# A change to a kernel

A Trainium2 kernel in raw Bass. Each change is traced through the code before it is run; then its result is given, and at the end why.

## The inputs

From the reference program:

~~~python
D_MODEL = 1024
BATCH = 1
SEQ = 256
DEPTH = 1
HEAD_DIM = 64
SB_HEADS = 8
DIL_GROUPS = ((128, 1), (512, 4), (2048, 16))
DIL_HEADS_PER_GROUP = 4
N_DIL_GROUPS = len(DIL_GROUPS)
DIL_HEADS = DIL_HEADS_PER_GROUP * N_DIL_GROUPS
SB_WIDTH = SB_HEADS * HEAD_DIM
DIL_WIDTH = DIL_HEADS * HEAD_DIM
DIL_OUT_WIDTH = DIL_HEADS_PER_GROUP * HEAD_DIM
IN_COLS = 3 * SB_WIDTH + 3 * DIL_WIDTH + 2 * D_MODEL
Q_BLOCK = 128
ROPE_THETA = 10000.0
PEER_HEADS = 8
PEER_NKEYS = 128
PEER_EXPERTS = PEER_NKEYS * PEER_NKEYS
PEER_QDIM = 256
PEER_HALF = PEER_QDIM // 2
PEER_TOPK = 16
PEER_TOKEN_CHUNK = 128
N_MOD = 6
EPS = 1e-6
PLE_DIM = 256
SGU_CHUNK = 128
SGU_GROUPS = 8
SGU_WIDTH = D_MODEL
SGU_GROUP_DIM = SGU_WIDTH // SGU_GROUPS
ATT_HEADS = 16
ATT_WIDTH = ATT_HEADS * HEAD_DIM
MOBA_BLOCK = 256
MOBA_TOPK = 3
Q_CHUNK = 64
REL_BUCKETS = 32
REL_MAX_DIST = 1024
D_FF = 4 * D_MODEL
SPLITS = (SGU_WIDTH, SGU_WIDTH, ATT_WIDTH, ATT_WIDTH, ATT_WIDTH, D_MODEL, D_MODEL)
def setup_inputs(seed=0):
    out = dict(first_inputs(seed))
    for name, value in second_inputs(seed + 1).items():
        if name != "x":
            out[name + "_2"] = value
    return out
def setup_inputs(seed=0):
    import zlib
    import numpy as np
    out = dict(_drawn_inputs(seed))
    spreads = {}
    factors = {'b_ada': 5.446,
     'g_mix': 8.0,
     'g_ffn': 6.124,
     'ln_v_g_2': 4.943,
     'ln_v_b_2': 8.0,
     'norm_ple_g_2': 26.278}
    for name, (base, spread) in spreads.items():
        noise = np.random.default_rng([zlib.crc32(name.encode()), seed]).standard_normal(out[name].shape)
        drawn = base * np.exp(spread * noise) if base else spread * noise
        out[name] = __import__('jax').numpy.asarray(drawn.astype(out[name].dtype))
    for name, factor in factors.items():
        out[name] = (out[name] * factor).astype(out[name].dtype)
    return out
~~~

## The kernel

This version passes the check below. Parts that the changes do not touch are left out, as marked.

~~~python
from contextlib import ExitStack
import numpy as np
import concourse.bass as bass
from concourse import mybir
F32 = mybir.dt.float32
U32 = mybir.dt.uint32
ALU = mybir.AluOpType
ACT = mybir.ActivationFunctionType
AX = mybir.AxisListType
P = 128
T, D = 256, 1024
TT, KC = T // P, D // P
HD = 64
SBW, DILW = 512, 768
SB_PAIRS = SBW // P
# ... lines 16 to 18 left out
NH, NK, TOPK = 8, 128, 16
NU = TT * NH
# ... lines 21 to 24 left out
EPS = 1e-6
SCALE = HD ** -0.5
GELU_A, GELU_C = 0.044715, float(np.sqrt(2.0 / np.pi))
# ... lines 28 to 35 stand in the diff
BANKS = ("M0", "M1", "SA", "S0", "S1", "T0", "T1", "OT")
VECTORS = ("c", "g_mix", "g_ffn", "g_final", "norm_mix_g_2", "norm_ffn_g_2", "norm_ple_g_2", "norm_final_g_2")
FIRST = [(s, j) for lo in (0, 2) for j in (lo, lo + 1) for s in ("sq", "sk")]
FIRST += [("sv", j) for j in range(SB_PAIRS)]
FIRST += [(s, x) for x in range(6) for s in ("dq", "dk")]
FIRST += [("dv", j) for j in range(6)]
FIRST += [(s, c) for c in range(KC) for s in ("ga", "gb")]
FIRST += [("br0", c) for c in range(KC)]
FIRST += [("out0", c) for c in range(KC)]
FIRST += [("lsv", j) for j in range(SB_PAIRS)] + [("q0", half) for half in (0, 1)]
FIRST += [("ldv", j) for j in range(4)] + [("q1", half) for half in (0, 1)]
FIRST += [("lga", 0), ("lgb", 0)]
GROUPS = [("v0", 4), ("v1", 4), ("bq0", 4), ("bk0", 4), ("bq1", 4), ("bk1", 4), ("va0", 4), ("va1", 4), ("u0", 4), ("u1", 4),
          ("ga0", 4), ("ga1", 4), ("gb0", 4), ("gb1", 4), ("plp", 2), ("wo0", 4), ("wo1", 4)]
# ... lines 50 to 67 stand in the diff
    ROW.append((by, rows[by]))
    rows[by] += 1
def late_gates(phase):
    return [(("lga", "lgb")[n % 2], n // 2) for n in range(4 * (phase + 1), 4 * (phase + 2))]
SHARED = len(FIRST)
for phase in range(-1, NH - 1):
    u = phase + 3
    if phase in (3, 4):
        what = "br1" if phase == 3 else "out1"
        FIRST += [(what, c) for c in range(3)] + [(f"q{u}", 0), (what, 3), (f"q{u}", 1)] + [(what, c) for c in range(4, KC)]
    elif phase < 3:
        FIRST += late_gates(phase)[2 if phase < 0 else 0:2] + [(f"q{u}", 0), (f"q{u}", 1)] + late_gates(phase)[2:]
    else:
        FIRST += [(f"q{u}", 0), (f"q{u}", 1)]
TURNS = 0
for n in range(LEAD + QUARTERS):
    if n >= LEAD:
        FIRST.append(("w0", n - LEAD))
    if has_turn(n):
        if TURNS // TOPK + NH + 2 < NU and TURNS % TOPK in (5, 7):
            FIRST.append((f"q{TURNS // TOPK + NH + 2}", TURNS % TOPK // 7))
        TURNS += 1
assert TURNS == NH * TOPK + 1
ALONE = len(FIRST)
FIRST += [("w1", n) for n in range(QUARTERS)]
KEPT = {("q8", half): ("q7", half) for half in (0, 1)}
SLOT, BEFORE = {}, {}
loads, held = [0] * RING, [None] * RING
order = list(range(RING))
for n, name in enumerate(FIRST):
    if n == SHARED:
        order = list(range(VR, RING))
    elif n == ALONE:
        order += list(range(VR))
    if name in KEPT:
        SLOT[name] = SLOT[KEPT[name]]
        order.append(SLOT[name][0])
        continue
    s = order.pop(0)
    if name not in KEPT.values():
        order.append(s)
    loads[s] += 1
    SLOT[name] = (s, 16 * loads[s])
    BEFORE[name] = held[s]
    held[s] = name
(X3_SQ, X3_ROOT, R3, X4_SQ, X4_ROOT, R4, R4H, LN_PART, _, LN_SUM, LN_NEG, LN_SQ, LN_ROOT, LN_INV, X5_SQ, _, X5_SUM, R5,
 X6_SQ, _, X6_SUM, X6_ROOT, R6, R6H, X7_SQ, _, _, X7_SUM, X7_ROOT, R7) = range(30)
LAST = ((("ple0", 0, 512), ("ple1", 512, 1024)), (("ple0", 0, 512), ("ple1", 512, 768), ("ple1b", 768, 1024)))
class Steps:
    def __init__(self, sem):
        self.sem, self.n, self.reg, self.per, self.at = sem, 0, None, 0, 0
    def tick(self):
        self.n += 1
        return self.sem
    def now(self):
        return self.n if self.reg is None else self.reg * self.per + self.n
    def enter(self, reg, per):
        self.reg, self.per, self.at = reg, per, self.n
# ... lines 126 to 128 left out
def build(nc, A, K, out):
    with ExitStack() as ctx:
        def sb(name, shape, dt=F32):
            return ctx.enter_context(nc.sbuf_tensor(name, shape, dt))
        def sem(name):
            return ctx.enter_context(nc.semaphore(name))
# ... lines 135 to 140 left out
        tmp = sb("tmp", [P, KC, T])
        merged = sb("merged", [P, KC, T])
# ... lines 143 to 159 left out
        def carve(*shape, dt=F32):
# ... lines 161 to 164 left out
            if dt is not F32:
# ... lines 166 to 173 left out
        qs, ks = carve(SB_PAIRS, T), carve(SB_PAIRS, T)
# ... lines 175 to 177 left out
        vd = carve(TT, DILW)
        osb, odl = carve(SB_PAIRS, T), carve(DIL_HP, T)
# ... lines 180 to 190 left out
        raw = tmp[:, 0:4, :].rearrange("p (a s) t -> p a s t", s=2)
        rope_a, rope_b = tmp[:, 4:6, :], tmp[:, 6:8, :]
        at_rows = carved[0]
        own_rows = carve(OWN, 2 * D)
        h_rows0 = carve(D)
# ... lines 196 to 217 left out
        dil_neg_max, dil_sum, dil_rcp = carve(2), carve(2), carve(2)
        sub = arena[:, at_gate:at_gate + 3 * 2 * NK].rearrange("p (a b n) -> p a b n", a=3, b=2)
        squares = tmp[:, 0:4, :].rearrange("p a t -> p (a t)").rearrange("p (c t) -> p c t", t=P)
# ... lines 221 to 226 stand in the diff
        at_attention, at_second = at_rows, at_gate + 3 * 2 * NK
        carved[0] = at_second
        x_tok = carve(TT, D)
        gt2_row = carve(D)
        rel0 = carve(AH, P)
        vec_a, vec_b = carve(D), carve(D)
        h_a, h_b = carve(KC, P), carve(KC, P)
        sgu_v, sgu_u = carve(D), carve(D)
        v_att = carve(TT, D)
# ... lines 236 to 252 left out
        z2 = merged[:, 0:2, :].rearrange("p a t -> p (a t)")
        sq2 = merged[:, 2:4, :].rearrange("p a t -> p (a t)")
        sguT = tmp[:, 0:4, :].rearrange("p a t -> p (a t)").rearrange("p (c t) -> p c t", t=P)
# ... lines 256 to 266 left out
        done = {b: sem(f"done_{b}") for b in BANKS}
        free = {b: sem(f"free_{b}") for b in BANKS}
# ... lines 269 to 271 left out
        tile_in = [sem(f"tile_in{s}") for s in range(RING)]
        vec_in, ident_in, x_in, key_in, const_in, const2_in = (
            sem(n) for n in ("vec_in", "ident_in", "x_in", "key_in", "const_in", "const2_in"))
        ada_in = [sem(f"ada_in{s}") for s in range(4)]
        ada_used, ada_ready, mod_ready = sem("ada_used"), sem("ada_ready"), sem("mod_ready")
        setup_done, silu_half, silu_ready = sem("setup_done"), sem("silu_half"), sem("silu_ready")
        sq_ready = sem("sq_ready")
        scaled, h_norm1, h_norm2 = sem("scaled"), sem("h_norm1"), sem("h_norm2")
        stick_z, stick_e, stick_ln, stick_sp, stick_d, stick_p = (
            sem(n) for n in ("stick_z", "stick_e", "stick_ln", "stick_sp", "stick_d", "stick_p"))
        roped_ready = sem("roped_ready")
# ... lines 283 to 289 stand in the diff
        tables_in, mask_in, sgu_ready = sem("tables_in"), sem("mask_in"), sem("sgu_ready")
        diag2_ready, vec_a_in, vec_b_in = sem("diag2_ready"), sem("vec_a_in"), sem("vec_b_in")
        x_sum, root_3, x_mid, root_4, r4_ready = (sem(n) for n in ("x_sum", "root_3", "x_mid", "root_4", "r4_ready"))
        gelu_sq, gelu_arg, gelu_th, gelu_done = (sem(n) for n in ("gelu_sq", "gelu_arg", "gelu_th", "gelu_done"))
        ln_mean, ln_root, v_normed = sem("ln_mean"), sem("ln_root"), sem("v_normed")
        soft_max, soft_exp, soft_inverse = sem("soft_max"), sem("soft_exp"), sem("soft_inverse")
        gate_th, gate_used, merged2 = sem("gate_th"), sem("gate_used"), sem("merged2")
        x_out2, x_ff2, root_6, r6_ready = sem("x_out2"), sem("x_ff2"), sem("root_6"), sem("r6_ready")
        ple_th, ple_used, x_ple, last_sq, r7_ready = (sem(n) for n in ("ple_th", "ple_used", "x_ple", "last_sq", "r7_ready"))
        sum_ready, root_7 = sem("sum_ready"), sem("root_7")
        o_gained, o_ready = sem("o_gained"), sem("o_ready")
        rel1_in = sem("rel1_in")
        out_done = sem("out_done")
        dve_step, act_step = sem("dve_step"), sem("act_step")
        def last_tanh(lo, hi):
            return z2 if hi <= 512 else sq2[:, lo - 512:hi - 512]
        block = ctx.enter_context(nc.Block())
        def tile_view(name):
            return A[name].rearrange("t p n -> p t n")
        w_in_v = tile_view("w_in")
        w_ada_v = A["w_ada"].rearrange("t p (c n) -> t p c n", c=KC)
# ... lines 311 to 316 left out
            bank, n = use[name]
            return free[bank], n + 1
# ... lines 319 to 329 stand in the diff
        def tile_tok(t):
            return slice(t * P, (t + 1) * P)
        @block.tensor
        def _(pe):
# ... lines 334 to 347 left out
            def tile(name):
                slot, landed = SLOT[name]
                pe.wait_ge(tile_in[slot], landed)
                return ring[:, slot]
# ... lines 352 to 359 left out
            def values(name, tt, tiles):
                bank = claim_m(name)
                for t in tiles:
                    tile(t)
                lo, n = SLOT[tiles[0]][0], len(tiles)
                for c in range(KC):
                    m = mm(bank[:, 0:n * P], hT[:, c, tile_tok(tt)], ring[:, lo:lo + n, c, :],
                           start=c == 0, stop=c == KC - 1)
                finish(m, name)
# ... lines 369 to 383 left out
            def stick_scores0():
                for j in range(SB_PAIRS):
# ... lines 386 to 422 left out
            def stick_out1(g):
                bank = claim("OT", ("stick1", g))
                r = head_rows(g)
                pe.wait_ge(*emptied(("lsv", 1)))
# ... lines 427 to 482 left out
            def dil_out1(i):
                bank = claim("OT", ("dilo1", i))
                pe.wait_ge(*emptied(("dvB", 1)))
                pe.wait_ge(*emptied(("ldvA", 1)))
# ... lines 487 to 497 left out
            def tile_gate(t, name):
                bank = claim_m(name)
                w = tile(name)
                for c in range(KC):
                    m = mm(bank[:, 0:P], w[:, c, :], hT[:, c, tile_tok(t)], start=c == 0, stop=c == KC - 1)
                finish(m, name)
# ... lines 504 to 557 left out
            def half_scores(half):
                name = ("sub", 0, half)
                bank = claim(("OT", "T0")[half], name)
                pe.wait_ge(*emptied(("q0", half)))
                finish(mm(bank[:, 0:NK], qT[:, half, :], keysT[:, half, :], start=True, stop=True), name)
            def accumulate(n):
                t, at = divmod(n, NH * TOPK)
                by, i = ROW[n]
                if by == "DVE":
                    return
                first, last = at == 0, at == NH * TOPK - 1
                if first:
                    claim("T0", ("y", t, 0))
                    claim("T1", ("y", t, 1))
                pe.wait_ge(diag_ready, i + 1)
                pe.wait_ge(*landed_rows(n))
                low = mm(twin[:, 0:512], dg[:, i % 8, :], down_row(n)[:, 0:512], start=first, stop=last)
                high = mm(twin[:, 512:1024], dg[:, i % 8, :], down_row(n)[:, 512:1024], start=first, stop=last)
                if last:
                    finish(low, ("y", t, 0))
                    finish(high, ("y", t, 1))
                    pe.wait_ge(*produced(("y", t, 1)))
                    pe.sem_inc(v_used, 1)
                else:
                    high.then_inc(v_used, 1)
# ... lines 583 to 643 left out
            values(("dvA", 0), 0, four)
            dil_turn0(0, 0)
            values(("dvB", 0), 0, two)
            rotate(5)
            dil_turn0(0, 1)
            values(("dvB", 1), 1, two)
            dil_out0(0)
            ada_columns(8)
            for c in range(KC):
                tile_gate(0, ("ga", c))
                tile_gate(0, ("gb", c))
# ... lines 655 to 678 left out
            for half in range(2):
                turn_rows(0, half, f"T{half}")
            stick_scores1(0)
# ... lines 682 to 689 stand in the diff
                    stick_sums1(0)
                elif at == (-1, 8):
                    stick_out1(0)
# ... lines 693 to 713 left out
                elif phase == 3 and k % 2 == 0:
                    branches(1, k // 2)
                elif phase == 4 and k % 2 == 0:
# ... lines 717 to 721 left out
                elif at in ((5, 13), (5, 14)):
                    turn_x(0, k - 13)
                elif at in ((6, 2), (6, 3)):
# ... lines 725 to 731 stand in the diff
                        query(phase + 3, (k - 5) // 2)
                    elif k == 10:
                        scores(phase + 3)
            for n in range(NH * TOPK):
# ... lines 736 to 743 stand in the diff
            def turn(t, name, sources):
                bank = claim(turned(t, turns[0]), name)
                turns[0] += 1
                for n, src in enumerate(sources):
# ... lines 748 to 763 left out
            def last_half(number):
                for name, lo, hi in LAST[1][1:]:
                    bank = claim_m((name, 1))
                    for q in range(4):
                        w = tile(("w1", number + q)).rearrange("p c n -> p (c n)").rearrange("p (c n) -> p c n", n=512)
                        for c in range(2):
                            m = mm(bank[:, 0:hi - lo], h_b[:, 2 * q + c, :], w[:, c, lo - 512:hi - 512],
# ... lines 771 to 816 left out
            def pieces(t, w, q):
# ... lines 818 to 850 left out
                elif at in ((26, 14), (26, 15)):
                    half = q - 14
                    pe.wait_ge(x_ff2, 2 * t + half + 1)
# ... lines 854 to 860 stand in the diff
                    for n in range(2):
                        step()
                    turn(0, ("x4", 0, 1), halves(x_tok[:, 0, :], 1))
                    step()
                number = 0
                for w, (name, count) in enumerate(GROUPS):
# ... lines 867 to 872 left out
                    for q in range(count):
# ... lines 874 to 890 left out
                        step()
                        pieces(t, w, q)
            places = iter(range(LEAD + QUARTERS))
            def gather_step():
                place = next(places)
                n = NH * TOPK + place
                if place < NH * TOPK:
                    beside(n // TOPK - 1, n % TOPK)
                if has_turn(place):
                    for r in due(n):
                        accumulate(r)
# ... lines 902 to 905 left out
        def last_use(name):
            what, n = name
            if what == "q7":
                return ("q8", n)
            if what == "sv":
                return ("sv", 0)
            if what == "lsv":
                return ("lsv", 1)
            if what == "dv":
                return ("dvA", 0) if n < 4 else ("dvB", 1)
            if what == "ldv":
                return ("ldvA", 1)
            return name
        @block.sync
        def _(eng):
            eng.dma_start(vecT[:, :], K["vecT"]).then_inc(vec_in, 16)
            eng.dma_start(xT[:, :, :].rearrange("p c t -> p (c t)"), A["x"]).then_inc(x_in, 16)
            for dst, n in ((tri, "tri"), (stick_neg, "stick_neg")):
                eng.dma_start(dst, K[n]).then_inc(const_in, 16)
            def source(name):
                what, n = name
# ... lines 927 to 942 left out
            def first_tiles(lo, hi):
                for name in FIRST[lo:hi]:
                    if name in KEPT:
                        continue
                    slot, _ = SLOT[name]
                    free_slot(name, slot)
                    src = source(name)
                    n = src.shape[1]
                    eng.dma_start(ring[:, slot].rearrange("p c n -> p (c n)")[:, 0:n], src).then_inc(tile_in[slot], 16)
            def free_slot(name, slot):
                held = BEFORE[name]
                if name[0] == "w1" and slot < VR and held[0] != "w1":
                    eng.wait_ge(v_used, rows["PE"])
                    eng.wait_ge(v_added, rows["DVE"])
                elif held is None:
                    return
                elif held[0] in ("w0", "w1") and isinstance(quarter_done[held], int):
                    eng.wait_ge(w_used, quarter_done[held])
                elif held[0] in ("w0", "w1"):
                    eng.wait_ge(*produced(quarter_done[held]))
                else:
                    eng.wait_ge(*produced(last_use(held)))
# ... lines 965 to 969 left out
            eng.dma_start(keysT[:, :, :].rearrange("p a b -> p (a b)"), A["peer_keys"]).then_inc(key_in, 16)
            first_tiles(12, FIRST.index(("q9", 0)))
# ... lines 972 to 974 left out
            eng.dma_start(sguT.rearrange("p a b -> p (a b)"), A["w_sgu_spatial_2"]).then_inc(mask_in, 16)
            eng.dma_start(pT[:, :, :].rearrange("p a b -> p (a b)"), A["p_2"]).then_inc(tables_in, 16)
            eng.dma_start(rel0.rearrange("p a b -> p (a b)"), A["rel0"]).then_inc(tables_in, 16)
            eng.dma_start(bsT, A["b_sgu_spatial_2"]).then_inc(tables_in, 16)
            eng.dma_start(vec_a, A["g_final"].partition_broadcast(P)).then_inc(vec_a_in, 16)
            eng.dma_start(vec_b, A["ln_v_g_2"].partition_broadcast(P)).then_inc(vec_b_in, 16)
            first_tiles(FIRST.index(("q9", 0)), ALONE - 12)
            for n in range(VR):
# ... lines 983 to 987 left out
            eng.dma_start(rel1.rearrange("p a b -> p (a b)"), A["rel1"]).then_inc(rel1_in, 16)
            first_tiles(ALONE + RING, len(FIRST))
# ... lines 990 to 992 left out
        def _(pool):
# ... lines 994 to 999 left out
            for ch in range(4, 12):
                if ch < 6:
                    pool.wait_ge(*produced(("ada", ch - 4)))
                else:
                    pool.wait_ge(ada_used, ch - 5)
# ... lines 1005 to 1019 stand in the diff
                    gather(u * TOPK + k)
        @block.scalar
        def _(act):
            st = Steps(act_step)
            F = nc.scalar.activation
            def copy(name, dst, width=T):
                act.wait_ge(*produced(name))
                F(dst, ps[use[name][0]][:, 0:width], ACT.Copy).then_inc(released(name), 1)
            def own():
                act.wait_ge(st.sem, st.now())
# ... lines 1030 to 1046 left out
            def stick_soft1(g):
                act.wait_ge(*emptied(("score1k0", g)))
                act.wait_ge(stick_z, 2 + g + 1)
                F(ez, zm, ACT.Abs).then_inc(st.tick(), 1)
                own()
                F(ez, ez, ACT.Exp, scale=-1.0).then_inc(st.tick(), 1)
                own()
                F(ez, ez, ACT.Ln, bias=ones[:, 0:1]).then_inc(stick_ln, 1)
# ... lines 1055 to 1069 left out
            def turned0(i, h):
                copy(("turn0", i, h), pt[:, h, 0:384], 384)
            def turned1(i, h):
                for part in range(2):
                    copy(("turn1", i, h, part), pt[:, h, 384 * part:384 * (part + 1)], 384)
# ... lines 1075 to 1091 left out
            def gate_expo(u):
                s = u % 2
                act.wait_ge(best_ready, u + 1)
                F(gate_w[:, s, :], best[:, s, :], ACT.Exp, bias=gate_n[:, s, :], accum_out=gate_s[:, s, :])\
                    .then_inc(gate_exp, 1)
# ... lines 1097 to 1100 left out
            def diagonal(n):
                u, k = divmod(n, TOPK)
                by, i = ROW[n]
                if by == "DVE":
                    return
                act.wait_ge(wgt_ready, n // 2 + 1)
                if i >= 8:
                    act.wait_ge(v_used, i - 7)
                F(dg[:, i % 8, :], ident[:, :], ACT.Copy, scale=wgt[:, u % 2, k:k + 1]).then_inc(diag_ready, 1)
            def gate_tile(t, s, c, name):
                act.wait_ge(*produced(name))
                F(gate[:, t * KC + c, s, :], ps[use[name][0]][:, 0:P], ACT.Tanh, scale=0.5).then_inc(released(name), 1)
# ... lines 1113 to 1117 left out
            for c in range(KC):
                F(tmp[:, c, :], xT[:, c, :], ACT.Square).then_inc(sq_ready, 1)
            act.wait_ge(*produced("norm1"))
            F(rt[:, :], ps["SA"][:, 0:T], ACT.Sqrt, bias=eps, scale=1.0 / D).then_inc(free["SA"], 1)
            act.wait_ge(scaled, 1)
            for c in range(KC):
                F(hT[:, c, :], tmp[:, c, :], ACT.Identity, bias=mod[0][:, c:c + 1], scale=gain[:, 0, c:c + 1])\
                    .then_inc(h_norm1, 1)
            def pair_take(j):
                copy(("sq", j), qs[:, j, :])
                copy(("sk", j), ks[:, j, :])
            def dil_raw(x):
                if x > 1:
                    act.wait_ge(roped_ready, x - 1)
                copy(("dq", x), raw[:, x % 2, 0, :])
                copy(("dk", x), raw[:, x % 2, 1, :])
# ... lines 1134 to 1139 left out
            copy(("sv", 0), vs[:, 0, :], SBW)
# ... lines 1141 to 1151 left out
            copy(("dvA", 0), vd[:, 0, 0:512], 512)
            turned0(0, 0)
            copy(("dvB", 0), vd[:, 0, 512:768])
            turned0(0, 1)
            copy(("dvB", 1), vd[:, 1, 512:768])
            dil_take(0, 0)
            for c in range(KC):
                for s, name in enumerate((("ga", c), ("gb", c))):
                    gate_tile(0, s, c, name)
# ... lines 1161 to 1176 left out
            for half in range(2):
                query_take(0, half)
                copy(("sub", 0, half), sub[:, 0, half, :], NK)
            for half in range(2):
                copy(("rows", 0, half), h_rows[0][:, half * 512:(half + 1) * 512], 512)
# ... lines 1182 to 1194 stand in the diff
                    stick_take(("stick1", 0), slice(0, HD), 1)
                    stick_old(1)
                elif at == (-1, 11):
                    stick_soft1(1)
# ... lines 1199 to 1230 left out
                elif phase == 4 and k % 2 == 1:
# ... lines 1232 to 1237 left out
                elif at in ((5, 10), (5, 12)):
                    half = (k - 10) // 2
                    copy(("rows", 1, half), h_rows[1][:, half * 512:(half + 1) * 512], 512)
                elif at in ((5, 14), (5, 15)):
                    copy(("xrows", 0, k - 14), x_tok[:, 0, (k - 14) * 512:(k - 13) * 512], 512)
                elif at in ((6, 3), (6, 4)):
                    copy(("xrows", 1, k - 3), x_tok[:, 1, (k - 3) * 512:(k - 2) * 512], 512)
                elif at == (6, 6):
                    for c in range(KC):
                        m = F(gt2_diag[:, c, :], ident[:, :], ACT.Copy, scale=mod[5][:, c:c + 1])
# ... lines 1248 to 1254 stand in the diff
                    if k in (6, 8):
                        query_take(phase + 3, (k - 6) // 2)
                    elif k == 11:
                        score_take(phase + 3)
# ... lines 1259 to 1274 stand in the diff
            def root(src, dst, signal, bias):
                F(col2[:, dst:dst + 1], col2[:, src:src + 1], ACT.Sqrt, bias=bias, scale=1.0 / D).then_inc(signal, 1)
            def gelu_take(name, t, n):
# ... lines 1278 to 1320 left out
            def taken(t, w, q):
# ... lines 1322 to 1343 left out
                elif at == (5, 1):
                    turned(("kT", t, 0), k2T[:, 0:4, tile_tok(t)])
                    act.wait_ge(v_normed, t + 1)
                    act.dma_start(vec_b, A["norm_final_g_2"].partition_broadcast(P)).then_inc(vec_b_in, 16)
                    if t == 0:
                        act.dma_start(vec_a, A["g_final"].partition_broadcast(P)).then_inc(vec_a_in, 16)
# ... lines 1350 to 1377 left out
                elif at == (15, 0):
                    copy(("plp0", t), half_of(ple, 0), 512)
                    copy(("plp1", t), half_of(ple, 1), 512)
# ... lines 1381 to 1419 left out
            def fourth_sum(t):
                act.wait_ge(x_mid, t + 1)
                act.dma_start(vec_a, A["ln_v_b_2"].partition_broadcast(P)).then_inc(vec_a_in, 16)
# ... lines 1423 to 1425 left out
            def ple_tanh(t, part):
                name, lo, hi = LAST[t][part]
                act.wait_ge(r6_ready, t + 1)
                act.wait_ge(*produced((name, t)))
                F(last_tanh(lo, hi), ps[use[(name, t)][0]][:, 0:hi - lo], ACT.Tanh, scale=col2[:, R6H:R6H + 1])\
# ... lines 1431 to 1433 left out
            def last_squares(t, part):
                _, lo, hi = LAST[t][part]
                act.wait_ge(x_ple, 2 * t + part + 1)
# ... lines 1437 to 1442 stand in the diff
                    fourth_sum(0)
                    for n in range(3):
                        step()
                act.wait_ge(r4_ready, t + 1)
                for w, (name, count) in enumerate(GROUPS):
                    for q in range(count):
                        taken(t, w, q)
                        step()
# ... lines 1451 to 1457 left out
                F(col2[:, X7_ROOT:X7_ROOT + 1], col2[:, X7_SQ + len(LAST[t]) - 1:X7_SQ + len(LAST[t])], ACT.Sqrt,
                  bias=col2[:, X7_SUM:X7_SUM + 1], scale=1.0 / D).then_inc(root_7, 1)
# ... lines 1460 to 1464 left out
                if t == 0:
                    act.wait_ge(o_ready, 1)
                    act.dma_start(out[0, tile_tok(t), 512:1024], half_of(o_tok, 1)).then_inc(out_done, 16)
                    act.dma_start(vec_b, A["ln_v_g_2"].partition_broadcast(P)).then_inc(vec_b_in, 16)
                else:
                    act.wait_ge(out_done, 4 * 16)
            places = iter(range(LEAD + QUARTERS))
            def gather_step():
                place = next(places)
                if has_turn(place):
                    gather_turn(NH * TOPK + place)
# ... lines 1476 to 1480 left out
        def _(dve):
            st = Steps(dve_step)
            V = nc.vector
            def own():
                dve.wait_ge(st.sem, st.now())
            def ada_chunk(ch):
                lo = BY_TENSOR[ch] * P
                a = ada_sum[:, ch % 3, lo:]
                slot = ada_slots[ch if ch < 4 else ch % 2]
# ... lines 1490 to 1492 left out
                for c in range(KC):
                    w = slot[:, c, lo:]
# ... lines 1495 to 1538 left out
            def stick_soft1(g):
                dve.wait_ge(stick_ln, 2 + g + 1)
                V.scalar_tensor_tensor(sp, zm, 0.0, ez, ALU.max, ALU.add).then_inc(stick_sp, 1)
# ... lines 1542 to 1653 left out
            def dot(n):
                u, k = divmod(n, TOPK)
                if n % (NH * TOPK) == 0:
                    for half in range(2):
                        dve.wait_ge(*emptied(("rows", u // NH, half)))
# ... lines 1659 to 1661 left out
            def gate_norm(u):
                s = u % 2
                dve.wait_ge(gate_exp, u + 1)
                V.reciprocal(gate_r[:, s, :], gate_s[:, s, :]).then_inc(st.tick(), 1)
                own()
                V.tensor_scalar(gate_w[:, s, :], gate_w[:, s, :], gate_r[:, s, :], 0.5, ALU.mult, ALU.mult)\
                    .then_inc(st.tick(), 1)
# ... lines 1669 to 1676 left out
            def weigh(n):
                s, ks = n // TOPK % 2, slice(n % TOPK - 1, n % TOPK + 1)
                dve.wait_ge(act_tanh, n // 2 + 1)
                own()
                V.scalar_tensor_tensor(wgt[:, s, ks], act_t[:, s, ks], 1.0, act_g[:, s, ks], ALU.add, ALU.mult)\
                    .then_inc(wgt_ready, 1)
# ... lines 1683 to 1692 left out
            V.tensor_tensor(tmp[:, :, :], xT[:, :, :], rstd[:, :].unsqueeze(1).broadcast_to([P, KC, T]), ALU.mult)\
# ... lines 1694 to 1747 left out
            ada_bias(11)
            route_half(0, 0)
            route_half(0, 1)
# ... lines 1751 to 1756 stand in the diff
                    stick_soft1(0)
                elif at == (-1, 5):
                    stick_less1(0)
                elif at == (-1, 9):
                    stick_mask1(1)
                elif at == (-1, 12):
                    stick_soft1(1)
# ... lines 1764 to 1781 left out
                elif phase == 3 and k % 2 == 1:
                    merge(1, k // 2)
                elif phase == 4 and k % 2 == 1:
# ... lines 1785 to 1791 stand in the diff
                u = phase + 2
                if u < NU:
                    if u == 1 and k == 0:
# ... lines 1795 to 1798 left out
                    elif k == 5:
                        route_best(u)
# ... lines 1801 to 1815 stand in the diff
                else:
                    add_own()
# ... lines 1818 to 1822 left out
            def add_row(n):
# ... lines 1824 to 1829 left out
                if i == 0:
                    dve.wait_ge(*produced((f"q{NH - 1}", 1)))
# ... lines 1832 to 1886 left out
            def ln_center(t):
# ... lines 1888 to 1890 left out
                V.tensor_scalar(c2(LN_NEG), c2(LN_SUM), -1.0 / D, None, ALU.mult).then_inc(st.tick(), 1)
# ... lines 1892 to 1960 left out
            def r5_squared(t):
# ... lines 1962 to 1964 left out
                V.tensor_scalar(c2(X5_SUM), c2(X5_SUM), 1.0 / D, EPS, ALU.mult, ALU.add).then_inc(st.tick(), 1)
# ... lines 1966 to 1975 left out
            def ple_add(t, part):
                _, lo, hi = LAST[t][part]
                th, xs = last_tanh(lo, hi), x_tok[:, t, lo:hi]
                dve.wait_ge(ple_th, 2 * t + part + 1)
                dve.wait_ge(*emptied((f"plp{lo // 512}", t)))
                V.scalar_tensor_tensor(th, th, 1.0, ple[:, lo:hi], ALU.add, ALU.mult).then_inc(st.tick(), 1)
                own()
                V.scalar_tensor_tensor(xs, th, 0.5, xs, ALU.mult, ALU.add).then_inc(x_ple, 1)
            def seventh_sum(t, part):
                dve.wait_ge(last_sq, 2 * t + part + 1)
                total = c2(X7_SUM)
                if part == 0:
                    V.tensor_scalar(total, c2(X7_SQ), 1.0 / D, EPS, ALU.mult, ALU.add).then_inc(sum_ready, 1)
                else:
                    dve.wait_ge(sum_ready, t + part)
                    V.scalar_tensor_tensor(total, c2(X7_SQ + part), 1.0 / D, total, ALU.mult, ALU.add).then_inc(sum_ready, 1)
# ... lines 1992 to 2050 left out
            def fourth_factor(t):
                dve.wait_ge(root_4, t + 1)
                V.reciprocal(c2(R4), c2(X4_ROOT)).then_inc(st.tick(), 1)
                own()
# ... lines 2055 to 2060 stand in the diff
                    normed(0)
                    for n in range(2):
                        step()
                    half_turned("x4", 0, 0, h_a, "norm_mix_g_2")
                    for n in range(2):
                        step()
                    half_turned("x4", 0, 1, h_a, "norm_mix_g_2")
                    fourth_factor(0)
                for w, (name, count) in enumerate(GROUPS):
                    for q in range(count):
                        added(t, w, q)
                        step()
# ... lines 2073 to 2075 left out
                for part in range(1, len(LAST[t])):
                    ple_add(t, part)
                    if part == len(LAST[t]) - 1:
                        _, lo, hi = LAST[t][part]
                        dve.wait_ge(x_ple, 2 * t + part + 1)
                        V.scalar_tensor_tensor(v_att[:, 1, lo:hi], x_tok[:, t, lo:hi], 1.0, x_tok[:, t, lo:hi], ALU.mult, ALU.mult,
# ... lines 2082 to 2087 left out
                dve.wait_ge(r7_ready, t + 1)
                dve.wait_ge(x_ple, 2 * t + len(LAST[t]))
                V.scalar_tensor_tensor(half_of(o_tok, 1), half_of(x_tok[:, t, :], 1), c2(R7), half_of(vec_b, 1),
# ... lines 2091 to 2097 stand in the diff
                if has_turn(place):
                    gather_turn(NH * TOPK + place)
            def no_step():
# ... lines 2101 to 2103 left out
def shape_constants():
    f = np.float32
    p, t = np.arange(P), np.arange(T)
    half = HD // 2
    inv = (f(10000.0) ** (-np.arange(half, dtype=f) / f(half))).astype(f)
    ang = (t.astype(f)[:, None] * inv[None, :]).astype(f)
    K = {"ident": np.eye(P, dtype=f), "tri": (p[:, None] >= p[None, :]).astype(f),
# ... lines 2111 to 2118 left out
    before = np.where(p[:, None] < p[None, :], 0, NEG)
# ... lines 2120 to 2140 left out
def lay_out(inputs):
# ... lines 2142 to 2147 left out
    x["norm_final_g_2"] = x["norm_final_g_2"].reshape(D)
    x["x"] = x["x"][0].reshape(T, KC, P).transpose(2, 1, 0).reshape(P, KC * T)
    x["peer_uv"] = np.concatenate([x.pop("peer_u")[0], x.pop("peer_v")[0]], 1)
    x["p_2"] = x["p_2"][0, 0].reshape(T, 2, P).transpose(2, 1, 0).reshape(P, 2 * T)
    x["peer_keys"] = x["peer_keys"][0].transpose(3, 0, 1, 2).reshape(P, 2 * NH * NK)
# ... lines 2153 to 2172 left out
def kernel(**inputs):
# ... lines 2174 to 2176 left out
    arrays, A, K = {}, {}, {}
    laid, vec = lay_out(inputs)
    for name, value in laid.items():
        arrays[f"in_{name}"] = np.ascontiguousarray(value)
        A[name] = nc.dram_tensor(f"in_{name}", arrays[f"in_{name}"].shape, F32, kind="ExternalInput").ap()
    constants = shape_constants()
    constants["vecT"] = vec
    for name, value in constants.items():
        arrays[f"const_{name}"] = np.ascontiguousarray(value)
        K[name] = nc.dram_tensor(f"const_{name}", value.shape, F32, kind="ExternalInput").ap()
# ... lines 2187 to 2190 left out
~~~

## The check

Each version is built for the chip and then run in the instruction-level simulator with its race detector on. The run must end, and the outputs must be finite and agree with the reference within bounds. A version can fail by a data race, a semaphore race, a deadlock, NaN or inf, wrong values, a read of memory that it has not written, or a refusal by the build. The simulator fills memory that was never written with NaN and refuses most reads of bytes that still belong to an earlier tile. The race detector takes semaphore waits and drains, with what follows from them, as order. Queue order serves between TensorE's matmuls and transposes, except in the row-tile case below; on another engine it does not order a compute instruction's write after an earlier compute instruction's read, whatever the distance. It also counts as data races, when nothing orders them, two engines on one PSUM bank and 32-partition quadrant, reads included; two matmuls from different row tiles of one tiling mode into one bank and quadrant; and two Pool instructions in which different Q7 cores both read or both write the same 16 partitions, the cores being counted from each operand's start partition. A wait on an engine's compute instruction covers its earlier compute instructions. Most reads of SBUF or PSUM bytes last written under another tensor's name are refused, padding included.

## Change 1, to the kernel above

~~~diff
--- before.py
+++ after.py
@@ -28,8 +28,9 @@
 NEG = -1e30
 LOWEST = -3.0e38
 RING = 12
-OWN, VR = 3, 8
-PAIRS = OWN + VR // 2
+OWN, LENT, VR = 3, 2, 8
+ROW_SLOTS = OWN + LENT + VR // 2
+EARLY = 63
 LAG = 2
 BY_TENSOR = (2, 2, 1, 1) + 8 * (0,)
 ARENA = 28964
@@ -50,18 +51,22 @@
 GROUPS += [(f"ff1{g}", 4) for g in range(8)] + [("ff20", 16), ("ff21", 16), ("ple0", 4), ("ple1", 4)]
 WINDOW = {name: w for w, (name, _) in enumerate(GROUPS)}
 QUARTERS = sum(n for _, n in GROUPS)
-LEAD = 6
+LEAD = 8
 def head_of(u):
     return u if u < NH else NU - 1 - u
 def has_turn(n):
     return n <= NH * TOPK
 def due(n):
-    t = max(0, n - 1) // (NH * TOPK) if n == NU * TOPK else n // (NH * TOPK)
-    lo, hi = t * NH * TOPK, (t + 1) * NH * TOPK
-    return [r for r in ((n - LAG,) if n < hi else range(hi - LAG, hi)) if r >= lo]
+    return [n - LAG] if LAG <= n < NU * TOPK else list(range(n - LAG, n)) if n == NU * TOPK else []
 def by_vector(n):
     u, k = divmod(n, TOPK)
     return u >= NH and (k % 4 == 3 if u < NU - 1 else k % 4 != 0 and k < 14)
+CYCLES = (0, 1, 2, 3, 4, 5, 7, 8, 6), (0, 1, 2, 5, 7, 8, 6)
+ROW_SLOT, landings = [], {s: [] for s in range(ROW_SLOTS)}
+for n in range(NU * TOPK):
+    s = CYCLES[0][n % 9] if n < EARLY else CYCLES[1][(n - EARLY) % 7]
+    ROW_SLOT.append((s, len(landings[s]) + 1, landings[s][-1] if landings[s] else None))
+    landings[s].append(n)
 ROW, rows = [], {"PE": 0, "DVE": 0}
 for n in range(NU * TOPK):
     by = "DVE" if by_vector(n) else "PE"
@@ -221,6 +226,7 @@
         tile_merged = merged[:, 0:4, :].rearrange("p a t -> p (a t)").rearrange("p (c t) -> p c t", t=P)
         h_rows = [h_rows0, merged[:, 4:8, :].rearrange("p a t -> p (a t)")]
         row_slots = [own_rows[:, n, :] for n in range(OWN)]
+        row_slots += [b[:, :, :].rearrange("p c t -> p (c t)") for b in (tmp, merged)]
         row_slots += [ring[:, n:n + 2, :, :].rearrange("p s c n -> p (s c n)") for n in range(0, VR, 2)]
         ada_slots = [arena[:, lo:lo + KC * 512].rearrange("p (c n) -> p c n", n=512)
                      for lo in (at_rows, at_rows + KC * 512, at_gate, at_dil)]
@@ -283,7 +289,7 @@
         dil_max, dil_exp, dil_inv, dil_p = sem("dil_max"), sem("dil_exp"), sem("dil_inv"), sem("dil_p")
         merged_tile, x_out1 = sem("merged_tile"), sem("x_out1")
         idx_ready, best_ready, gate_exp = sem("idx_ready"), sem("best_ready"), sem("gate_exp")
-        rows_in = [sem(f"rows_in{s}") for s in range(PAIRS)]
+        rows_in = [sem(f"rows_in{s}") for s in range(ROW_SLOTS)]
         dotted, v_used, v_added = sem("dotted"), sem("v_used"), sem("v_added")
         act_arg, act_tanh, wgt_ready, diag_ready = sem("act_arg"), sem("act_tanh"), sem("wgt_ready"), sem("diag_ready")
         w_used = sem("w_used")
@@ -319,11 +325,11 @@
         def released(name):
             return free[use[name][0]]
         def up_row(n):
-            return row_slots[n % PAIRS][:, 0:D]
+            return row_slots[ROW_SLOT[n][0]][:, 0:D]
         def down_row(n):
-            return row_slots[n % PAIRS][:, D:2 * D]
+            return row_slots[ROW_SLOT[n][0]][:, D:2 * D]
         def landed_rows(n):
-            return rows_in[n % PAIRS], 16 * (n // PAIRS + 1)
+            return rows_in[ROW_SLOT[n][0]], 16 * ROW_SLOT[n][1]
         def row_taken(n):
             by, i = ROW[n]
             return (v_added if by == "DVE" else v_used), i + 1
@@ -682,8 +688,10 @@
             for half in range(2):
                 query(1, half)
             scores(1)
+            values(("ldvA", 1), 1, [("ldv", j) for j in range(4)])
+            for name in late_gates(-1)[0:2]:
+                tile_gate(1, name)
             values(("lsv", 1), 1, [("lsv", j) for j in range(SB_PAIRS)])
-            values(("ldvA", 1), 1, [("ldv", j) for j in range(4)])
             def beside(phase, k):
                 at = (phase, k)
                 if at == (-1, 3):
@@ -725,7 +733,7 @@
                     turn_x(1, k - 2)
                 elif at in ((6, 8), (6, 9)):
                     spread_gt2(k - 8)
-                if phase < 3 and k in (1, 4, 9, 12):
+                if phase < 3 and k in ((9, 12) if phase < 0 else (1, 4, 9, 12)):
                     tile_gate(1, late_gates(phase)[(1, 4, 9, 12).index(k)])
                 if phase + 3 < NU:
                     if k in (5, 7):
@@ -736,8 +744,6 @@
                 beside(n // TOPK - 1, n % TOPK)
                 for r in due(n):
                     accumulate(r)
-            for r in range(NH * TOPK - LAG, NH * TOPK):
-                accumulate(r)
             def turned(t, n):
                 return "OT" if t == 0 else ("OT", "T0", "T1")[n % 3]
             turns = [0]
@@ -854,7 +860,7 @@
                     turn(t, ("x6", t, half), halves(x_tok[:, t, :], half))
             def second_block(t, step):
                 if t == 0:
-                    for n in range(3):
+                    for n in range(LAG + 3):
                         step()
                     pe.wait_ge(x_mid, 1)
                     turn(0, ("x4", 0, 0), halves(x_tok[:, 0, :], 0))
@@ -1005,15 +1011,16 @@
                 pool.dma_start(ada_slots[ch % 2], w_ada_v[ch]).then_inc(ada_in[ch % 2], 16)
             def gather(n):
                 u, k = divmod(n, TOPK)
-                if n >= PAIRS:
-                    pool.wait_ge(*row_taken(n - PAIRS))
-                elif n >= OWN:
-                    for slot in (2 * (n - OWN), 2 * (n - OWN) + 1):
+                s, _, held = ROW_SLOT[n]
+                if held is not None:
+                    pool.wait_ge(*row_taken(held))
+                elif s >= OWN + LENT:
+                    for slot in (2 * (s - OWN - LENT), 2 * (s - OWN - LENT) + 1):
                         name = [name for name in FIRST[:SHARED] if SLOT[name][0] == slot][-1]
                         pool.wait_ge(*produced(last_use(name)))
-                pool.indirect_dma_start(row_slots[n % PAIRS], None, A["peer_uv"],
+                pool.indirect_dma_start(row_slots[s], None, A["peer_uv"],
                                         bass.IndirectOffsetOnAxis(ap=expert[:, u % 3, k:k + 1], axis=0))\
-                    .then_inc(rows_in[n % PAIRS], 16)
+                    .then_inc(rows_in[s], 16)
             for u in range(NU):
                 pool.wait_ge(idx_ready, u + 1)
                 for k in range(TOPK):
@@ -1182,13 +1189,16 @@
             stick_old(0)
             for half in range(2):
                 query_take(1, half)
+            gate_expo(0)
             score_take(1)
+            stick_soft1(0)
+            copy(("ldvA", 1), vd[:, 1, 0:512], 512)
+            for s, (what, c) in enumerate(late_gates(-1)[0:2]):
+                gate_tile(1, s, c, (what, c))
             def beside(phase, k):
                 at = (phase, k)
-                if at == (-1, 1):
-                    stick_soft1(0)
+                if at == (-1, 4):
                     copy(("lsv", 1), vs[:, 1, :], SBW)
-                    copy(("ldvA", 1), vd[:, 1, 0:512], 512)
                 elif at == (-1, 6):
                     stick_prob1(0)
                 elif at == (-1, 9):
@@ -1248,7 +1258,7 @@
                     m.then_inc(diag2_ready, 1)
                 elif at in ((6, 9), (6, 10)):
                     copy(("gt2", k - 9), gt2_row[:, (k - 9) * 512:(k - 8) * 512], 512)
-                if phase < 3 and k in (2, 5, 10, 13):
+                if phase < 3 and k in ((10, 13) if phase < 0 else (2, 5, 10, 13)):
                     name = late_gates(phase)[(2, 5, 10, 13).index(k)]
                     gate_tile(1, ("lga", "lgb").index(name[0]), name[1], name)
                 if phase + 3 < NU:
@@ -1259,16 +1269,14 @@
             def gather_turn(n):
                 if n < NU * TOPK:
                     beside(n // TOPK - 1, n % TOPK)
-                    if n % TOPK == 0:
-                        gate_expo(n // TOPK)
+                    if n % TOPK == 12 and n // TOPK + 1 < NU:
+                        gate_expo(n // TOPK + 1)
                 for r in due(n):
                     diagonal(r)
                 if n % 2 == 1:
                     gelu_tanh(n)
             for n in range(NH * TOPK):
                 gather_turn(n)
-            for r in range(NH * TOPK - LAG, NH * TOPK):
-                diagonal(r)
             def square_sum(t, src, junk, at, done_after=None):
                 m = F(junk, src, ACT.Square, accum_out=col2[:, at:at + 1])
                 return m
@@ -1437,6 +1445,8 @@
                 square_sum(t, x_tok[:, t, lo:hi], v_att[:, 1, lo:hi], X7_SQ + part).then_inc(last_sq, 1)
             def second_block(t, step):
                 if t == 0:
+                    for n in range(LAG):
+                        step()
                     middle_sum(0)
                     for n in range(3):
                         step()
@@ -1751,6 +1761,7 @@
             route_best(0)
             route_index(0)
             stick_mask1(0)
+            gate_norm(0)
             def beside(phase, k):
                 at = (phase, k)
                 if at == (-1, 2):
@@ -1785,7 +1796,7 @@
                     out1_update(1, k // 2)
                 elif at == (5, 0):
                     tile_scale(1)
-                elif at == (7, 0):
+                elif at == (6, 13):
                     dve.wait_ge(mask_in, 2 * 16)
                     V.tensor_tensor(sguT, sguT, sgu_mask.unsqueeze(1).broadcast_to([P, KC, P]), ALU.mult)\
                         .then_inc(sgu_ready, 1)
@@ -1801,15 +1812,15 @@
                     elif k == 8:
                         route_index(u)
             def gather_turn(n):
-                if n % 2 == 0 and n % (NH * TOPK) > 0 or n == NU * TOPK:
+                if n % 2 == 0 and n > 0:
                     weigh(n - 1)
                 if n < NU * TOPK:
                     beside(n // TOPK - 1, n % TOPK)
                 for r in due(n):
                     add_row(r)
                 if n < NU * TOPK:
-                    if n % TOPK == 1:
-                        gate_norm(n // TOPK)
+                    if n % TOPK == 14 and n // TOPK + 1 < NU:
+                        gate_norm(n // TOPK + 1)
                     dot(n)
                     if n % 2 == 1:
                         activate(n)
@@ -2055,6 +2066,8 @@
                 V.tensor_scalar(c2(R4H), c2(R4), 0.5, None, ALU.mult).then_inc(r4_ready, 1)
             def second_block(t, step):
                 if t == 0:
+                    for n in range(LAG):
+                        step()
                     residual(0)
                     for n in range(2):
                         step()
@@ -2091,7 +2104,6 @@
                                        ALU.mult, ALU.mult).then_inc(o_ready, 1)
             for n in range(NH * TOPK):
                 gather_turn(n)
-            weigh(NH * TOPK - 1)
             places = iter(range(LEAD + QUARTERS))
             def gather_step():
                 place = next(places)
~~~

### Trace

1. The diff in order.
   - Constants: `LENT = 2` row slots are added, `ROW_SLOTS` = 3+2+4 = 9, `EARLY = 63`, and `LEAD` goes 6 to 8.
   - `due` now lags across the tile boundary. `CYCLES`, `ROW_SLOT` and `landings` map row to slot.
   - `row_slots` gains `tmp` and `merged`. `rows_in` has nine semaphores. `up_row`, `down_row` and `landed_rows` use the table.
   - PE: `values(("ldvA", 1), ...)`, then `tile_gate(1, name)` for two late gates, then `values(("lsv", 1), ...)`. The in-loop gates of phase -1 shrink to k = 9 and 12. The drain at the tile boundary goes, and `second_block` takes LAG more steps.
   - Pool: `gather` waits by the `held` row.
   - ACT: `gate_expo(0)`, `stick_soft1(0)`, the ldvA copy and two gates move before the loop. The lsv copy moves to (-1, 4). `gate_expo(u+1)` sits at k = 12.
   - DVE: `gate_norm(0)` goes before the loop and later ones to k = 14. The SGU mask moves to (6, 13). `weigh` runs over the boundary.

2. Row slot shapes. `tmp` and `merged` are [128, 8, 256], so "p c t -> p (c t)" gives 2048 floats, equal to 2*D. `up_row` is elements 0:1024 (chunks 0 to 3) and `down_row` is 1024:2048 (chunks 4 to 7). The shape matches `own_rows[:, n, :]`.

3. The table by hand.
   - n = 0..8 take slots 0,1,2,3,4,5,7,8,6, each with landing 1 and held None. n = 9 takes slot 0 with landing 2 and held 0.
   - n = 57 takes slot 3 and n = 58 takes slot 4; these are the last rows there. n = 62 takes slot 6. n = 63 starts the 7-cycle at slot 0, held 54. Row 69 takes slot 6, held 62.
   - The thresholds are 16 times the landing number. Each refill waits `row_taken(held)`, so one slot never has two DMAs in flight on its semaphore.

4. Does later use of `merged` meet row 58? `merge(1, 0)` stands at phase 3, k = 1, which is n = 65. `accumulate(58)` runs at n = 60. DVE's own read of chunks 0..3 by `dot(58)` precedes `activate(59)`, and `weigh(59)` at n = 60 waits `act_tanh`, which follows that work. The up half is ordered by that wait. The ACT write of `h_rows[1]` (chunks 4..7) comes at (5, 10), n = 106. By then `diagonal` has waited `v_used` at `i - 7`, well past row 58.

5. Does `sguT` over `tmp[:, 0:4]` meet row 57? Sync issues it after `first_tiles(12, FIRST.index(("q9", 0)))`, whose last loads are the out1 tiles of phase 4. The last of those wait on PE products from n >= 80. `accumulate(57)` precedes them on PE, and it waited `diag_ready`, which follows DVE's `dot(57)`. That is ordered. Any other users of `tmp` during phases -1 to 2 would be in omitted lines.

6. The reordered PE block needs ring slots. FIRST is counted:
   - sq/sk 8 entries, sv to 12, dq/dk to 24, dv to 30, ga/gb to 46, br0 to 54, out0 to 62.
   - lsv at 62..65, q0 at 66, 67, ldv at 68..71, q1 at 72, 73, then `("lga", 0)` at 74 and `("lgb", 0)` at 75. SHARED = 76.
   - None of these is in KEPT or its values, so `order` is plain round robin over 12 and the slot is the index mod 12.
   - lsv 0..3 take slots 2, 3, 4, 5. ldv takes 8..11. q1 takes 0, 1. lga 0 takes slot 2 and lgb 0 takes slot 3.

7. The gather's initial ring waits under this map. Slot 5 (ring 0, 1) waits for q1, slot 7 (ring 4, 5) for lsv 2 and 3, slot 8 (ring 6, 7) for q0, and slot 6 (ring 2, 3) for lga 0 and lgb 0. These wait on PE products only, and offset `s - OWN - LENT` matches the list of `row_slots`.

8. Can `tile_gate(1, ("lga", 0))` run before `values(("lsv", 1), ...)`? `late_gates(-1)[0:2]` is n = 0, 1, so lga 0 and lgb 0. `tile_gate` calls `tile(name)`, which does `pe.wait_ge(tile_in[slot], landed)`. Slot 2 is loaded by indices 2, 14, 26, 38, 50, 62 and 74, so lga 0 is load 7 and `landed` is 112. After lsv 0 lands, `tile_in[2]` stands at 96.

9. Who brings it to 112? Sync's `first_tiles(12, ...)` reaches index 74 and calls `free_slot(("lga", 0), 2)`. `BEFORE[("lga", 0)]` is `held[2]`, which is `("lsv", 0)`. The name is not w1 and the held tile is neither None nor w0/w1, so the last branch runs: `eng.wait_ge(*produced(last_use(held)))`. `last_use` has `if what == "lsv": return ("lsv", 1)`. Sync therefore waits for PE's product ("lsv", 1), and only then issues the DMA.

10. PE's new order is ldvA 1, gate lga 0, gate lgb 0, then lsv 1. PE stops on `tile_in[2] >= 112`, and the matmul that finishes ("lsv", 1) stands behind it in the same stream. Sync waits for that matmul. Before the change lsv 1 came first and lga 0 only at (-1, 1), so the circle was open.

11. Could another load supply the 16? Only `first_tiles` is shown incrementing `tile_in`, and index 74 is the next load for slot 2. The bytes themselves agree: `values(("lsv", 1), ...)` reads `ring[:, 2:6]`, so lga 0 cannot be put there earlier without destroying lsv 0. The bodies of `produced` and `claim_m` are omitted, but `finish(m, name)` of lsv 1 lies after the blocked wait in any case.

12. Correction of scope for step 7: its wait on lga 0 for slot 6 is downstream of this block and never passes either. Rows 0..7 may still be gathered in part.

13. The remaining places, briefly.
   - `due(128)` = [126] and `due(256)` = [254, 255], so each row comes once and `second_block` adds LAG steps to compensate.
   - `gate_expo(0)` waits `best_ready` 1, which `route_index(0)` gives before the DVE loop. `gate_norm(0)` follows `route_index(0)`, and ACT's `gate_expo(0)` comes before its `score_take(1)`. No second circle is seen among the printed lines.

14. Weighing. The wait circle of steps 8 to 10 is closed by program order on two streams and holds on every schedule. Possible races on the lent buffers in unseen lines rank below it. The forecast is a deadlock just before the gather loop, with PE at slot 2's `tile_in` and sync at the product ("lsv", 1).

Verdict before the run: it deadlocks (chance of passing: 3 in 100).

### Result

The version deadlocked.

~~~text
DeadlockException: Deadlock detected!
simulate(): machine quiescent with 49 timeline(s) still parked — deadlock:
  core 0 I-1007: parked on SemWait { wait: SyncWait { sync_type: semaphore, id: 118, ant_name: Some("tile_in2"), wait_mode: sem_ge_imm, wait_value: Some(112), wait_reg: None }, receive_overhead_ns: 29 }
  core 0 I-4337: parked on SemWait { wait: SyncWait { sync_type: semaphore, id: 101, ant_name: Some("done_M1"), wait_mode: sem_ge_imm, wait_value: Some(32), wait_reg: None }, receive_overhead_ns: 0 }
  core 0 I-5074: parked on SemWait { wait: SyncWait { sync_type: semaphore, id: 101, ant_name: Some("done_M1"), wait_mode: sem_ge_imm, wait_value: Some(32), wait_reg: None }, receive_overhead_ns: 8 }
  core 0 I-6308: parked on SemWait { wait: SyncWait { sync_type: semaphore, id: 101, ant_name: Some("done_M1"), wait_mode: sem_ge_imm, wait_value: Some(31), wait_reg: None }, receive_overhead_ns: 8 }
[cut]
~~~

## Trying a fix

Steps 8 to 10 found it: I-1007 is PE at `tile_in2` 112 for lga 0. The `done_M1` 32 waits likely want lsv 1 and 31 lga 0. PE must finish lsv 1 first; ACT's copy must also precede the gates, or the M bank stays full.

~~~diff
--- before.py
+++ after.py
@@ -690,7 +690,7 @@
             scores(1)
             values(("ldvA", 1), 1, [("ldv", j) for j in range(4)])
+            values(("lsv", 1), 1, [("lsv", j) for j in range(SB_PAIRS)])
             for name in late_gates(-1)[0:2]:
                 tile_gate(1, name)
-            values(("lsv", 1), 1, [("lsv", j) for j in range(SB_PAIRS)])
             def beside(phase, k):
                 at = (phase, k)
@@ -1194,11 +1194,10 @@
             stick_soft1(0)
             copy(("ldvA", 1), vd[:, 1, 0:512], 512)
+            copy(("lsv", 1), vs[:, 1, :], SBW)
             for s, (what, c) in enumerate(late_gates(-1)[0:2]):
                 gate_tile(1, s, c, (what, c))
             def beside(phase, k):
                 at = (phase, k)
-                if at == (-1, 4):
-                    copy(("lsv", 1), vs[:, 1, :], SBW)
-                elif at == (-1, 6):
+                if at == (-1, 6):
                     stick_prob1(0)
                 elif at == (-1, 9):
~~~

lsv 1 now waits only for tiles at slots 2 to 5, so sync can load lga 0 and lgb 0 after it. PE and ACT handle ldvA, lsv, lga and lgb in one order, so no M bank closes a new circle. The copy still waits for its product. The remaining risk is a race on the lent `tmp` and `merged`, or another fault in unprinted lines that the deadlock hid. Chance of passing: 73 in 100.

The patched version passed the check.

The pass confirms that the two moves together end the deadlock; the patched version was not run on a chip. They cure the fault but give up the lsv 1 copy at (-1, 4) and the gates' place ahead of lsv 1. The load order in `FIRST` may be another place to mend. "must also precede the gates" guesses at the unprinted `claim_m` and is too wide: with two alternating M banks, only lgb 0 reuses lsv 1's bank. No run tested the copy alone. "waits only for tiles" is false: `bank = claim_m(name)` comes first.

## Why change 1 failed

The deciding rule is in the code: `free_slot` lets a load go only after the last use of the tile it replaces, as `last_use` gives it. Before the change PE ran lsv 1 ahead of the loop and took the first gate only at (-1, 1). A chip would hang too: the Trainium skill's page "Debugging Trainium Hangs" names an unsatisfiable set of semaphore waits as a usual cause.

The trace in hindsight. The forecast of a deadlock was right, and steps 6 and 8 to 10 decided it. Step 12's "Rows 0..7 may still be gathered in part" is too wide. Row 6 takes slot 7, whose ring slots 4 and 5 hold lsv 2 and 3. `last_use` maps both to `("lsv", 1)`, so Pool stops there and at most rows 0 to 5 can be gathered. Step 7 lists that wait without following it. Steps 4 and 5 rest partly on left-out bodies; step 5 says so for other users of `tmp`. The patched version keeps the lent buffers and passes, which settles those doubts for the checker, along with step 13's search for a second circle.

To carry over. When consumers of tiles from a shared ring are reordered, check for each moved consumer which tile its load replaces. Neither that load nor one issued before it in the same queue may wait for a use that itself waits for the consumer. Where that use, as `last_use` gives it, is on the consumer's engine, it must come first in that engine's stream.
